# A change to a kernel

A Trainium2 kernel in raw Bass. Each change is traced through the code before it is run; then its result is given, and at the end why.

## The inputs

From the reference program:

~~~python
D_MODEL = 1024
BATCH = 1
SEQ = 512
DEPTH = 2
DEC_BATCH = 8
DEC_SEQ = 16
PAST_LEN = 256
CHUNK = 64
WINDOW = 128
WINDOW_CHUNKS = WINDOW // CHUNK
H_A = 8
KV_A = 2
G_A = H_A // KV_A
HD_A = 64
H_B = 8
Q_LORA = 384
KV_LORA = 256
NOPE_B = 64
ROPE_B = 32
HALF_B = ROPE_B // 2
V_B = 64
ROPE_THETA = 10000.0
N_BUCKETS = 32
MAX_DISTANCE = 128
D_FF = int(math.ceil(8 * D_MODEL / 3 / 256)) * 256
EPS = 1e-6
QBLOCK = 128
NEG = -1e30
SPLITS = [H_A * HD_A, KV_A * HD_A, KV_A * HD_A, Q_LORA, KV_LORA, ROPE_B, D_MODEL, D_MODEL]
D_IN = sum(SPLITS)
SPLIT_IDX = [int(i) for i in np.cumsum(SPLITS)[:-1]]
kernel_name = 'hybrid_swa_sink_mla_streaming_step'
_drawn_inputs = setup_inputs
def setup_inputs(seed: int = 0) -> dict:
    key = jax.random.key(seed)
    ks = jax.random.split(key, 24)
    def nrm(i, shape, scale):
        return jax.random.normal(ks[i], shape, jnp.float32) * scale
    wrows = min(WINDOW, PAST_LEN)
    return {
        'x_prompt': nrm(0, (BATCH, SEQ, D_MODEL), 1.0),
        'x_sample': nrm(1, (DEC_BATCH, DEC_SEQ, D_MODEL), 1.0),
        'cache_a_k': nrm(2, (DEPTH, DEC_BATCH, wrows, KV_A, HD_A), 1.0),
        'cache_a_v': nrm(3, (DEPTH, DEC_BATCH, wrows, KV_A, HD_A), 1.0),
        'cache_b_ckv': nrm(4, (DEPTH, DEC_BATCH, PAST_LEN, KV_LORA), 1.0),
        'cache_b_kpe': nrm(5, (DEPTH, DEC_BATCH, PAST_LEN, ROPE_B), 1.0),
        'rel_table': nrm(6, (N_BUCKETS, H_A), 0.5),
        'g_mix': 1.0 + nrm(7, (DEPTH, D_MODEL), 0.01),
        'w_in': nrm(8, (DEPTH, D_MODEL, D_IN), D_MODEL ** -0.5),
        'sink_a': nrm(9, (DEPTH, H_A), 0.5),
        'g_cq': 1.0 + nrm(10, (DEPTH, Q_LORA), 0.01),
        'w_uq': nrm(11, (DEPTH, Q_LORA, H_B * (NOPE_B + ROPE_B)), Q_LORA ** -0.5),
        'g_ckv': 1.0 + nrm(12, (DEPTH, KV_LORA), 0.01),
        'w_ukv': nrm(13, (DEPTH, KV_LORA, H_B * (NOPE_B + V_B)), KV_LORA ** -0.5),
        'w_oa': nrm(14, (DEPTH, H_A * HD_A, D_MODEL), (H_A * HD_A) ** -0.5),
        'w_ob': nrm(15, (DEPTH, H_B * V_B, D_MODEL), (H_B * V_B) ** -0.5),
        'w_out': nrm(16, (DEPTH, D_MODEL, D_MODEL), D_MODEL ** -0.5),
        'g_ffn': 1.0 + nrm(17, (DEPTH, D_MODEL), 0.01),
        'w_gate': nrm(18, (DEPTH, D_MODEL, D_FF), D_MODEL ** -0.5),
        'w_up': nrm(19, (DEPTH, D_MODEL, D_FF), D_MODEL ** -0.5),
        'w_down': nrm(20, (DEPTH, D_FF, D_MODEL), D_FF ** -0.5),
        'g_final': 1.0 + nrm(21, (D_MODEL,), 0.01),
    }
def setup_inputs(seed=0):
    import zlib
    import numpy as np
    out = dict(_drawn_inputs(seed))
    spreads = {}
    factors = {'g_mix': 5.52,
     'sink_a': 64.0,
     'g_cq': 8.0,
     'g_ckv': 5.74,
     'g_ffn': 5.419,
     'g_final': 30.078}
    for name, (base, spread) in spreads.items():
        noise = np.random.default_rng([zlib.crc32(name.encode()), seed]).standard_normal(out[name].shape)
        drawn = base * np.exp(spread * noise) if base else spread * noise
        out[name] = __import__('jax').numpy.asarray(drawn.astype(out[name].dtype))
    for name, factor in factors.items():
        out[name] = (out[name] * factor).astype(out[name].dtype)
    return out
~~~

## The kernel

This version passes the check below. Parts that the changes do not touch are left out, as marked.

~~~python
import math
from contextlib import ExitStack
import numpy as np
import concourse.bass as bass
from concourse import mybir
F32 = mybir.dt.float32
F32R = mybir.dt.float32r
ALU = mybir.AluOpType
ACT = mybir.ActivationFunctionType
AX = mybir.AxisListType
P = 128
D_MODEL, DEPTH = 1024, 2
SEQ, DEC_BATCH, DEC_SEQ, PAST = 512, 8, 16, 256
CHUNK, WINDOW = 64, 128
KV_A, G_A, HD_A = 2, 4, 64
H_B, NOPE, ROPE, V_B = 8, 64, 32, 64
Q_LORA, KV_LORA = 384, 256
# ... lines 18 to 22 left out
HALF = T // 2
KD = D_MODEL // P
KQ, KC = Q_LORA // P, KV_LORA // P
N_CHUNK = SEQ // CHUNK
N_QT = SEQ // P
# ... lines 28 to 32 left out
REL = 192
FF_PASSES = [5, 4, 4, 4, 5]
FF_LEAD = 4
PAIRS = D_FF // P - FF_LEAD
KH = KD // 2
A11, S2, A12, S3, S1, A22, S4 = range(7)
N_IN = 12
GATES = 2 * KD
GATES_A = 1 + N_CHUNK // 2 + DEC_BATCH // 4
GATE_B, GATE_SB = GATES_A, GATES_A + 6
# ... lines 43 to 46 left out
UNIT_OUT = UNIT_MERGE + KD
UNIT_FF = UNIT_OUT + KD
UNIT_DOWN = UNIT_FF + 2 * FF_LEAD
UNITS = UNIT_DOWN + KD * len(FF_PASSES)
# ... lines 51 to 57 left out
TILE_FF = TILE_OUT + KD
TILE_DOWN = TILE_FF + 2 * FF_LEAD
TILES = TILE_DOWN + KD * len(FF_PASSES)
AHEAD_RAW, AHEAD_HI = 4, 2
# ... lines 62 to 66 left out
J_A, J_SA, J_B, J_SB = 0, N_CHUNK, N_CHUNK + DEC_BATCH, N_CHUNK + DEC_BATCH + N_QT * H_B
# ... lines 68 to 160 left out
        self.kept, self.each, self.at = self.base, each, self.n
# ... lines 162 to 167 left out
def build(nc, io):
    with ExitStack() as ctx:
# ... lines 170 to 178 left out
        def sem(name):
            return ctx.enter_context(nc.semaphore(name))
# ... lines 181 to 184 left out
        w_hi, w_lo = keep("w_hi", [P, 2, KD * P], F32R), keep("w_lo", [P, 2, KD * P], F32R)
        ident, ones = keep("ident", [P, P]), keep("ones", [P, P])
        rope_cos, rope_sin, rope_sign = keep("rope_cos", [P, T]), keep("rope_sin", [P, T]), keep("rope_sign", [P, 1])
        rstd = keep("rstd", [P, T])
# ... lines 189 to 214 left out
        cvn = at("cvn", [P, DEC_BATCH, KV_LORA], F32, B0)
# ... lines 216 to 238 left out
        tmp = [at(f"tmp{i}", [P, T], F32, H0 + 4 * T * i) for i in range(3)]
# ... lines 240 to 253 left out
        act_hi, act_lo = at("act_hi", [P, n_act, T], F32R, A0), at("act_lo", [P, n_act, T], F32R, A0 + n_act * T * 4)
# ... lines 255 to 288 left out
        def part_source(i, o):
            if o in part_raw:
                return part_raw[o][:, :]
            unit, half = raw_part[o]
# ... lines 293 to 296 left out
        acc = ctx.enter_context(nc.psum_tensor("acc", [P, 2, 2, 512], F32))
        psS = ctx.enter_context(nc.psum_tensor("psS", [P, 2, 512], F32))
# ... lines 299 to 312 left out
        s_w_hi, s_w_lo, w_started = sem("w_hi_made"), sem("w_lo_made"), sem("unit_started")
        acc_full, s_evac = sem("acc_full"), sem("evacuated")
# ... lines 315 to 326 left out
        s_sprep, s_sprep_c = sem("sprep_done"), sem("sprep_copied")
        s_spread, s_kcopy = sem("kpe_spread"), sem("odd_keys_copied")
        s_qpe, s_cvn_zero = sem("q_pe_copied"), sem("new_values_cleared")
# ... lines 330 to 333 left out
        s_sig, s_mix, s_silu, s_act = sem("gate_tanh_done"), sem("mix_ready"), sem("silu_done"), sem("act_ready")
# ... lines 335 to 353 left out
        cache_out, new_out, y_out = sem("cache_rows_out"), sem("new_rows_out"), sem("y_out")
# ... lines 355 to 373 left out
        def _(sp):
            sp.dma_start(w_raw[:, 0, :], io["w"][0]).then_inc(w_loaded[0], 16)
            sp.dma_start(g_norm[:, :, :], io["g_norm"]).then_inc(g_loaded, 16)
            sp.dma_start(w_raw[:, 1, :], io["w"][1]).then_inc(w_loaded[1], 16)
            for k in range(KD // 2, KD):
                sp.dma_start(xT[:, k, :], io["xT"][:, k, :]).then_inc(x_loaded[k], 16)
            sp.dma_start(table[:, :], io["rel_table"]).then_inc(table_loaded, 16)
            sp.dma_start(onehot[:, :], io["onehot"]).then_inc(table_loaded, 16)
            def load(n, slot, cols=KD * P):
                sp.wait_ge(s_w_hi, n - 1)
                sp.wait_ge(s_w_lo, n - 1)
                sp.dma_start(w_raw[:, slot, 0:cols], io["w"][n][:, 0:cols]).then_inc(w_loaded[slot], 16)
            def pair_converted(now, unit):
                sp.wait_ge(s_sum, 4 * now + (4 if unit == 0 else 3))
                sp.wait_ge(s_part_lo, max(OPERAND[now, A11], OPERAND[now, A12]) if unit == 0 else OPERAND[now, A22])
            def load_pair(l, i, unit):
                r = raw_of(i)
                sp.dma_start(raw[r][:, unit, :], io["w_pairs"][l * PAIRS + i][:, unit, :]).then_inc(pair_loaded[r][unit], 16)
            def loads(l, first, count):
                with sp.Fori(0, count // 2) as i:
                    for s in range(2):
                        load(l * UNITS + i * 2 + (first + s), s)
            for n in range(2, AHEAD_RAW):
                load(n, n % 2)
            for name, t in (("g_cq", g_cq), ("g_ckv", g_ckv), ("sink_p", sink_p), ("sink_s", sink_s)):
                sp.dma_start(t[:, :, :], io[name]).then_inc(const_loaded, 16)
            sp.dma_start(ident[:, :], io["ident"]).then_inc(const_loaded, 16)
            for name, t in (("rope_cos", rope_cos), ("rope_sin", rope_sin), ("rope_sign", rope_sign)):
                sp.dma_start(t[:, :], io[name]).then_inc(const_loaded, 16)
# ... lines 403 to 422 stand in the diff
                for n in range(N_IN + 2, UNIT_UQ + 3):
                    load(l * UNITS + n, n % 2)
                    if n - 3 >= N_IN:
                        store_gate(n - 3 - N_IN)
                    if n == N_IN + 6:
                        wait_alone(sp, s_kpe, l + 1)
                        sp.wait_ge(s_evac, l * TILES + (CREDIT + N_IN))
                        sp.wait_ge(s_ckv, l * KC + KC)
                        sp.dma_start(io["new_k"][l], kT[:, :]).then_inc(new_out, 16)
                        sp.dma_start(io["new_v"][l], vT[:, :]).then_inc(new_out, 16)
                        sp.dma_start(io["new_ckv"][l], ckvT[:, :, :]).then_inc(new_out, 16)
                        sp.dma_start(io["new_kpe"][l], kpeT[NOPE:QK_B, :]).then_inc(new_out, 16)
                for n in range(UNIT_UQ + 3, UNIT_GB + 2):
                    load(l * UNITS + n, n % 2)
                    if n == UNIT_UQ + 3:
                        sp.wait_ge(s_q, l * 2 + 2)
                        for half in range(2):
                            sp.dma_start(io["turned"][l, half], tmp[half][:, :]).then_inc(q_stored, 16)
                    elif n == UNIT_UQ + 4:
                        sp.wait_ge(new_out, l * 64 + 64)
                        sp.wait_ge(q_stored, l * 32 + 32)
                        for half in range(2):
                            sp.dma_start(qB[NOPE + 16 * half:NOPE + 16 * (half + 1), :, :],
                                         io["turned"][l, half].rearrange("(h i) t -> i h t", i=16)).then_inc(q_moved, 16)
                    if n == UNIT_GB:
                        sp.wait_ge(acc_full, l * TILES + TILE_UK)
                        sp.dma_start(kB[NOPE:QK_B, :, :], kpeT[NOPE:QK_B, 0:SEQ].unsqueeze(1).to_broadcast([ROPE, H_B, SEQ])
                                     ).then_inc(s_spread, 16)
                sp.wait_ge(s_evac, l * TILES + (CREDIT + TILE_MERGE))
                sp.dma_start(w_ukT[:, :, :], io["w_ukT"][l]).then_inc(heads_loaded, 16)
# ... lines 453 to 456 left out
                for b in range(DEC_BATCH):
                    s = b % 4
                    if b >= 4:
                        sp.wait_ge(s_scored, l * JOBS + (J_SB + b - 3))
                    sp.dma_start(cb_t[:, s, :, 0:PAST], io["cb_t"][l * DEC_BATCH + b]).then_inc(bcache_loaded[s], 16)
                    sp.dma_start(cb_p[0:ROPE, s, 0:PAST], io["cb_p"][l * DEC_BATCH + b]).then_inc(bcache_loaded[s], 16)
                    if b == 0 or b >= 4:
                        sp.wait_ge(s_pv, l * JOBS + (J_SB + b - 3 if b else J_SB))
                    sp.dma_start(cb_v[:, s, :, :], io["cb_v"][l * DEC_BATCH + b]).then_inc(bvalues_loaded[s], 16)
                    if b == 3:
                        sp.wait_ge(s_sprep, l * 8 + 4)
                        sp.dma_start(w_uv[:, :, :], io["w_uv"][l]).then_inc(uv_loaded, 16)
# ... lines 469 to 473 left out
                def gates_back(c):
# ... lines 475 to 478 left out
                    for q in range(2):
                        sp.wait_ge(gates_stored[q], l * (8 * GATES) + 16 * (c + 1))
                        sp.dma_start(tmp[2 * (c % 2) + q][:, :], io["gates"][l * GATES + (2 * c + q)]).then_inc(gates_in[c % 2], 16)
# ... lines 482 to 496 left out
                for i in range(PAIRS):
                    for u in range(2):
                        if i == 0 or (i > 1 and turn_of(i - 1) is not None):
                            sp.wait_ge(s_w_hi, l * UNITS + (plain - 1 + u))
                            sp.wait_ge(s_w_lo, l * UNITS + (plain - 1 + u))
                        elif i == 1:
                            sp.wait_ge(acc_full, l * TILES + TILE_DOWN)
# ... lines 504 to 510 left out
                if l < DEPTH - 1:
                    for n in range(AHEAD_RAW):
                        load(l * UNITS + (UNITS + n), n % 2)
            for n, (a, b) in enumerate(DVE_Y):
                sp.wait_ge(s_y, n + 1)
                sp.dma_start(io["yT"][:, a:b, :], xT[:, a:b, :]).then_inc(y_out, 16)
            sp.wait_ge(y_out, 16 * (len(DVE_Y) + len(POOL_Y)))
            sp.wait_ge(new_out, 4 * 16 * DEPTH)
            sp.wait_ge(cache_out, 32)
        @block.gpsimd
        def _(pool):
            pool.memset(eps[:, :], EPS).then_inc(consts_made, 1)
            def lows(first, count):
                with pool.Fori(0, count // 2) as i:
                    for s in range(2):
# ... lines 526 to 534 stand in the diff
                now = l * PAIRS + i
                if i == 0:
                    pool.wait_ge(s_nlo, nlo_count(l, 2, 4))
                src = raw[raw_of(i)]
                a11, a12 = src[:, 0, 0:KH * P], src[:, 0, KH * P:KD * P]
                a21, a22 = src[:, 1, 0:KH * P], src[:, 1, KH * P:KD * P]
                for u in range(2):
                    pool.wait_ge(pair_loaded[raw_of(i)][u], 16 * RAW_USE[now])
                for n, (o, x, y, op) in enumerate(((S1, a21, a22, ALU.add), (S2, part_raw[S1][:, :], a11, ALU.subtract),
                                                   (S3, a11, a21, ALU.subtract), (S4, a12, part_raw[S2][:, :], ALU.subtract))):
# ... lines 545 to 549 left out
            for l in range(DEPTH):
                first = 2 if l == 0 else 0
                lows(l * UNITS + first, UNIT_FF + 2 - first)
                for n in range(2, 2 * FF_LEAD):
                    low(l * UNITS + (UNIT_FF + n))
                for i in range(PAIRS):
                    sums(l, i)
# ... lines 557 to 563 stand in the diff
                pool.tensor_tensor(xT[:, k, :], xT[:, k, :], rstd[:, :], ALU.mult).then_inc(s_y_pool, 1)
# ... lines 565 to 578 stand in the diff
                now = l * PAIRS + i
                made[0] += 1
                assert made[0] == OPERAND[now, o]
                if o in part_raw:
                    act.wait_ge(s_sum, 4 * now + 1 + (S1, S2, S3, S4).index(o))
                else:
                    unit = raw_part[o][0]
                    act.wait_ge(pair_loaded[raw_of(i)][unit], 16 * RAW_USE[now])
                if i > 0:
                    act.wait_ge(s_product, PRODUCT[now - 1, o])
                elif o == A11:
                    act.wait_ge(acc_full, l * TILES + TILE_FF)
                else:
                    act.wait_ge(acc_full, l * TILES + TILE_DOWN)
# ... lines 593 to 595 left out
            def p1_copy(l, i):
# ... lines 597 to 600 left out
                act.activation(half_p1[(i + 1) % 2][:, 0:HALF], bank_a[bank_set(i)], ACT.Copy).then_inc(s_p1, 1)
            def silu_first(l, i):
                now = l * PAIRS + i
                act.wait_ge(s_act, l * (D_FF // P) + (FF_LEAD + i))
# ... lines 605 to 609 left out
            def act_high(l, i):
                act.wait_ge(s_times, l * PAIRS + i + 1)
                act.activation(two(act_hi[:, act_block(i), :]), halves(0), ACT.Copy).then_inc(s_ahi, 1)
# ... lines 613 to 622 left out
            def lead_root(l):
# ... lines 624 to 626 left out
                sqt.fire(act.activation(rstd5[:, :], psU[:, 1, 0:T // P], ACT.Sqrt, bias=eps[:, 0:1], scale=1.0 / D_MODEL))
                act.wait_ge(s_lead_spread, l + 1)
                act.activation(two(rstd[:, :]), psS[:, :, 0:HALF], ACT.Copy).then_inc(s_lead_copied, 1)
                high(l, UNIT_FF + 2)
            def lead_silu(l, t):
                act.wait_ge(s_evac, l * TILES + (CREDIT + TILE_FF + 2 * t + 1))
                act.activation(half_p1[0][:, :], half_p1[0][:, :], ACT.Silu).then_inc(s_silu, 1)
            def lead_high(l, t):
                act.wait_ge(s_evac, l * TILES + (CREDIT + TILE_FF + 2 * t + 2))
                act.activation(act_hi[:, t, :], half_p1[0][:, :], ACT.Copy).then_inc(s_ahi, 1)
            def lead_pairs(l):
                norm_high(l, 0)
                lead_silu(l, 0)
                mixed_high(l, 0)
# ... lines 641 to 659 stand in the diff
                part_high(l, 0, A12)
                part_high(l, 0, S3)
                p1_copy(l, 0)
                part_high(l, 0, S1)
                lead_high(l, 3)
                part_high(l, 0, A22)
                part_high(l, 0, S4)
            def cycle(l, i):
                turn, last = turn_of(i), i == PAIRS - 1
                if i > 0:
                    p1_copy(l, i)
                    part_high(l, i, S1)
                    part_high(l, i, A22)
                if turn is not None:
                    high(l, UNIT_DOWN + KD * turn, cols=FF_PASSES[turn] * P)
                elif not last:
# ... lines 676 to 686 stand in the diff
                    part_high(l, i + 1, S2)
# ... lines 688 to 701 stand in the diff
                act.dma_start(xT[:, k, :], io["xT"][:, k, :]).then_inc(x_loaded[k], 16)
            def first_hi(n):
                act.wait_ge(w_loaded[n], 16)
                act.activation(w_hi[:, n, :], w_raw[:, n, :], ACT.Copy).then_inc(s_w_hi, 1)
            def first_square(k):
# ... lines 707 to 730 left out
            def turn(l, j, pieces):
# ... lines 732 to 735 left out
            def out_copy(l, j, dst, src):
                act.wait_ge(s_pv, l * JOBS + (j + 1))
                act.activation(dst, src, ACT.Copy).then_inc(s_o, 1)
# ... lines 739 to 779 left out
            def jobs(l, first, last, exp, turn, out, lead):
                exp(l, first)
                for j in range(first, last):
# ... lines 783 to 789 left out
                    else:
                        out(l, j - 1)
                        if gate_ended(j - 1) is not None:
                            sigmoid(l, gate_ended(j - 1))
                    if gate_started(j) is not None:
                        high(l, gate_unit(gate_started(j)) + 1)
                out(l, last - 1)
                if gate_ended(last - 1) is not None:
                    sigmoid(l, gate_ended(last - 1))
            for l in range(DEPTH):
                sqr.layer(l)
                sqt.layer(l)
                for m in range(N_IN):
                    if m == 0:
                        act.wait_ge(acc_full, l * TILES + 1)
                        high(l, AHEAD_HI)
# ... lines 806 to 814 stand in the diff
                        if m == 2:
                            act.wait_ge(s_cq_scaled, l * 2 + 2)
                        else:
                            act.wait_ge(s_evac, l * TILES + (CREDIT + m))
                        sqr.fire(act.activation(sq[:, (m - 1) % 2, :], cq_raw[:, m - 1, :], ACT.Square))
                    elif m == 4:
                        act.wait_ge(stat_done, l * 4 + 2)
                    if m in (4, 5):
                        act.wait_ge(s_evac, l * TILES + (CREDIT + m))
                        sqr.fire(act.activation(sum_c[:, :] if m == 4 else sq[:, 1, :], ckvT[:, m - 4, :], ACT.Square))
                    if m == 6:
                        root(l, 2, psU, rstd_c, KV_LORA)
                    if 1 < m < N_IN - 1:
                        high(l, m + AHEAD_HI)
# ... lines 829 to 840 left out
                for t, (u, block_) in enumerate(UQ_AT):
                    if block_ == 0:
                        high(l, UNIT_UQ + u + 1)
                    if t >= 2:
                        act.wait_ge(acc_full, l * TILES + (TILE_UQ + t + 1))
# ... lines 846 to 848 left out
                for c in range(H_B // 2):
                    act.wait_ge(acc_full, l * TILES + (TILE_UK + c + 1))
                    act.activation(kB[0:NOPE, 2 * c + 1, :], acc[NOPE:P, c % 2, 0, :], ACT.Copy).then_inc(s_kcopy, 1)
# ... lines 852 to 854 left out
                for r in range(8):
                    if r == 4:
                        high(l, gate_unit(GATE_SB) + 2)
                    act.wait_ge(s_sprep, l * 8 + (r + 1))
# ... lines 859 to 864 left out
                    else:
                        if r == 4:
                            act.wait_ge(s_cvn_zero, l + 1)
# ... lines 868 to 871 left out
                act.activation(obT[:, :, SEQ:T], free3(psS[:, 0, :]), ACT.Copy).then_inc(s_obs_c, 1)
# ... lines 873 to 882 left out
                for c in range(KD):
                    high(l, UNIT_OUT + c + AHEAD_HI)
                    act.wait_ge(s_evac, l * TILES + (CREDIT + TILE_OUT + c + 1))
# ... lines 886 to 894 left out
                unit, tile = UNIT_DOWN + KD * p, TILE_DOWN + KD * p
                if True:
                    if l == DEPTH - 1:
                        n_k = n
                        act.wait_ge(s_warm, DEPTH * 4)
                        act.activation(warm[:, :], eps[:, :], ACT.Sqrt).then_inc(s_warm, 1)
                        for c in range(KD):
                            if c < KD - 2:
                                high(l, unit + c + 2, cols=n_k * P)
                            for n, (t0, t1) in enumerate([(0, T)] if c < KD - 1 else [(0, CUT), (CUT, T)]):
                                if c < KD - 1:
                                    act.wait_ge(s_evac, l * TILES + (CREDIT + tile + c + 1))
# ... lines 907 to 909 left out
                                    act.wait_ge(s_final_add, c - 2)
                                act.activation(sum_x[:, t0:t1] if c == 0 else sq[:, c % 2, t0:t1], xT[:, c, t0:t1],
                                               ACT.Square).then_inc(s_final_sq, 1)
                            if c < KD - 1:
                                act.activation(xT[:, c, :], xT[:, c, :], ACT.Copy,
# ... lines 915 to 928 stand in the diff
            act.wait_ge(s_tokens, 1)
            act.activation(rstd5[:, :], psU[:, 1, 0:T // P], ACT.Sqrt, bias=eps[:, 0:1], scale=1.0 / D_MODEL).then_inc(s_tok_root, 1)
            act.activation(xT[:, KD - 1, :], xT[:, KD - 1, :], ACT.Copy, scale=g_norm[:, 2 * DEPTH, KD - 1:KD]).then_inc(s_xg, 1)
            act.wait_ge(s_spread_again, 1)
            act.activation(two(rstd[:, :]), acc2(0), ACT.Copy).then_inc(spread_copied, 1)
            for n, k in enumerate(POOL_Y):
                act.wait_ge(s_y_pool, n + 1)
                act.dma_start(io["yT"][:, k, :], xT[:, k, :]).then_inc(y_out, 16)
        @block.tensor
        def _(pe):
            def unit_ready(n):
                pe.wait_ge(s_w_lo, n + 1)
            def tile_free(m):
                pe.wait_ge(s_evac, m + 1)
            def reduce_sum(src, dst):
# ... lines 944 to 1063 left out
            def gate_blocks(l, g, blocks):
                if blocks[0] == 0:
                    if g > 0:
                        pe.wait_ge(s_gate_evac, l * GATES + (g if gate_acc(g) == gate_acc(g - 1) else g - 1))
                for k in blocks:
                    slot = gate_unit(g, k) % 2
                    new = k == 0 or gate_unit(g, k) != gate_unit(g, k - 1)
                    if new:
                        unit_ready(l * UNITS + gate_unit(g, k))
                    whi, wlo = w_hi[:, slot, k * P:(k + 1) * P], w_lo[:, slot, k * P:(k + 1) * P]
                    for w, x, s0, s1 in ((whi, h_hi, k == 0, False), (whi, h_lo, False, False), (wlo, h_hi, False, k == KD - 1)):
                        for half in range(2):
                            last = pe.matmul(acc[:, gate_acc(g), half, 0:HALF], w, x[:, k, half * HALF:(half + 1) * HALF],
                                             start=s0, stop=s1)
                            if new:
                                last.then_inc(w_started, 1)
                                new = False
                if blocks[-1] == KD - 1:
                    last.then_inc(gate_full, 1)
            def jobs(l, first, last, score, turn, pv, ahead, lead, blocks):
# ... lines 1084 to 1089 left out
                for j in range(first, last):
# ... lines 1091 to 1097 left out
                    if n > before:
                        gate_blocks(l, g, range(k + before, k + n))
                    if j + 1 < last:
                        turn(l, j + 1)
            def head_jobs(l):
                for j in range(J_B, J_B + 4):
                    score_b(l, j)
                gate_blocks(l, GATE_B, range(KD))
                turn_b(l, J_B)
                for j in range(J_B, J_SB, 2):
                    for e in (j, j + 1):
                        if j + 4 < J_SB:
                            score_b(l, e + 4)
                        g, k, n = gate_part(e) or (0, 0, 0)
                        if n:
# ... lines 1113 to 1118 stand in the diff
            def pair(l, i, unit, tile_, hi, lo, n_k, last_wait=None):
                for s in range(2):
                    u, m = l * UNITS + (unit + s), l * TILES + (tile_ + s)
                    if i is not None:
                        u, m = u + i * 2, m + i * 2
                    unit_ready(u)
                    tile_free(m)
                    passes(tile_ + s, s, [(k, hi[:, k, :], lo[:, k, :]) for k in range(n_k)], True, last_wait)
            def token_sums(src, first, last_, start, stop):
                for j in range(first, last_):
                    out = pe.matmul(psU[:, 1, j:j + 1], src[:, j * P:(j + 1) * P], ones[:, 0:1], start=start and j == first,
                                    stop=stop, skip_group_check=True)
                return out
            def first_pair(l, unit, tile_, h_seen, sums):
                for s in range(2):
                    unit_ready(l * UNITS + (unit + s))
                    tile_free(l * TILES + (tile_ + s))
                    for k in range(KD):
# ... lines 1137 to 1147 left out
                        for w, x, s0, s1 in ((w_hi, h_hi, k == 0, False), (w_hi, h_lo, False, False), (w_lo, h_hi, False, k == KD - 1)):
                            for half in range(2):
                                last = pe.matmul(acc[:, s, half, 0:HALF], w[:, s, k * P:(k + 1) * P],
                                                 x[:, k, half * HALF:(half + 1) * HALF], start=s0, stop=s1)
                                if s0 and half == 0:
                                    last.then_inc(w_started, 1)
                    last.then_inc(acc_full, 1)
            def lead_block(l, s, k, h_seen):
# ... lines 1156 to 1160 left out
                for w, x, s0, s1 in ((w_hi, h_hi, k == 0, False), (w_hi, h_lo, False, False), (w_lo, h_hi, False, k == KD - 1)):
                    for half in range(2):
                        last = pe.matmul(acc[:, s, half, 0:HALF], w[:, s, k * P:(k + 1) * P],
                                         x[:, k, half * HALF:(half + 1) * HALF], start=s0, stop=s1)
                        if s0 and half == 0:
                            last.then_inc(w_started, 1)
                if k == KD - 1:
                    last.then_inc(acc_full, 1)
# ... lines 1169 to 1191 left out
            def passes(m, slot, blocks, starts, last_wait=None, between=None):
                for a, (bi, xh, xl) in enumerate(blocks):
                    final = a == len(blocks) - 1
                    if last_wait is not None and final:
                        pe.wait_ge(*last_wait)
                    if between is not None and a == len(blocks) // 2:
                        between()
                    whi, wlo = w_hi[:, slot, bi * P:(bi + 1) * P], w_lo[:, slot, bi * P:(bi + 1) * P]
                    for w, x, s0, s1 in ((whi, xh, a == 0, False), (whi, xl, False, False), (wlo, xh, False, final)):
                        for half in range(2):
                            last = pe.matmul(acc[:, m % 2, half, 0:HALF], w, x[:, half * HALF:(half + 1) * HALF],
                                             start=s0, stop=s1)
                            if starts:
                                last.then_inc(w_started, 1)
                                starts = False
                last.then_inc(acc_full, 1)
            def down(l, p):
                unit, tile_ = UNIT_DOWN + KD * p, TILE_DOWN + KD * p
# ... lines 1210 to 1219 stand in the diff
                products[0] += 1
                assert products[0] == PRODUCT[now, o]
                first, second = slice(0, HALF), slice(HALF, T)
                out, xh, xl, cols, fresh = {
                    A11: (bank_a[y], b11_hi, b11_lo, first, True), A12: (bank_a[y], b2_hi, b2_lo, first, False),
# ... lines 1225 to 1227 left out
                if o == A11 and i == 0:
                    pe.wait_ge(s_evac, l * TILES + (CREDIT + TILE_DOWN - 1))
# ... lines 1230 to 1232 left out
                elif o == A11 and now >= 2:
                    pe.wait_ge(s_silu_a, now - 1)
                    pe.wait_ge(s_last_two, now - 1)
                    if y == 0:
                        pe.wait_ge(s_evac, l * TILES + (CREDIT + TILE_DOWN + KD * sum(1 for j in range(i) if turn_of(j) is not None)))
                elif o == S1 and i == 0:
                    pe.wait_ge(s_evac, l * TILES + (CREDIT + TILE_DOWN))
# ... lines 1240 to 1248 left out
                for k in range(KH):
                    whi, wlo = part_hi[o][:, k * P:(k + 1) * P], part_lo[o][:, k * P:(k + 1) * P]
# ... lines 1251 to 1253 left out
            def last_tiles(l, unit, tile_, n_k):
# ... lines 1255 to 1261 left out
                for part, (t0, t1) in enumerate([(0, CUT), (CUT, T)]):
                    for k in range(n_k):
                        whi, wlo = w_hi[:, s, k * P:(k + 1) * P], w_lo[:, s, k * P:(k + 1) * P]
# ... lines 1265 to 1268 left out
            for l in range(DEPTH):
# ... lines 1270 to 1312 left out
                for c in range(H_B // 2):
# ... lines 1314 to 1319 left out
                    for k in range(KC):
                        b = c * KC + k
                        whi, wlo = w_hi[:, ks, b * P:(b + 1) * P], w_lo[:, ks, b * P:(b + 1) * P]
                        for w, x, s0, s1 in ((whi, c_hi, k == 0, False), (whi, c_lo, False, False), (wlo, c_hi, False, k == KC - 1)):
                            last = pe.matmul(acc[:, m % 2, 0, :], w, x[:, k, :], start=s0, stop=s1)
                            if s0 and c == 0:
                                last.then_inc(w_started, 1)
                    last.then_inc(acc_full, 1)
                unit_ready(l * UNITS + (UNIT_UKV + 1))
                for t in range(N_QT):
                    m = TILE_UV + t
                    tile_free(T0 + m)
                    if t < 2:
                        pe.wait_ge(s_kcopy, l * (H_B // 2) + (H_B // 2 - 1 + t))
                    for k in range(KC):
                        whi, wlo = w_hi[:, vs, k * 512:(k + 1) * 512], w_lo[:, vs, k * 512:(k + 1) * 512]
                        xh, xl = c_hi[:, k, t * P:(t + 1) * P], c_lo[:, k, t * P:(t + 1) * P]
                        for x, w, s0, s1 in ((xh, whi, k == 0, False), (xh, wlo, False, False), (xl, whi, False, k == KC - 1)):
                            last = pe.matmul(acc[:, m % 2, 0, :], x, w, start=s0, stop=s1)
                            if s0 and t == 0:
                                last.then_inc(w_started, 1)
                    last.then_inc(acc_full, 1)
                pe.wait_ge(q_moved, l * 32 + 32)
# ... lines 1343 to 1349 stand in the diff
                    for a in range(KC):
                        for hh in range(2):
                            h = 2 * r + hh
                            col = (2 * a + hh) * P
                            last = pe.matmul(bank[r][:, col:col + P], w_ukT[:, h, a * P:(a + 1) * P], qB[0:NOPE, h, SEQ:T],
                                             start=True, stop=True, skip_group_check=True)
                    last.then_inc(s_sprep, 1)
                gate_blocks(l, GATE_SB, range(4, 6))
                pe.wait_ge(s_qpe, l + 1)
                for r in range(4):
# ... lines 1360 to 1365 left out
                    last.then_inc(s_sprep, 1)
# ... lines 1367 to 1426 left out
        def _(dve):
# ... lines 1428 to 1441 left out
            qr = signal("q", s_q, 2)
# ... lines 1443 to 1450 left out
            def then(s, ins, alone=False):
                v = s.fire(ins)
                if alone:
                    wait_alone(dve, s.sem, v)
                else:
                    dve.wait_ge(s.sem, v)
# ... lines 1457 to 1635 left out
            def mix_rows(l, k):
                n, src, dst = (l * KH + k) * 3, rows[k % 2], mixed[k % 2]
# ... lines 1638 to 1720 left out
            def cycle(l, i, down_tile):
                turn, last = turn_of(i), i == PAIRS - 1
# ... lines 1723 to 1764 left out
            for l in range(DEPTH):
# ... lines 1766 to 1799 left out
                for j in range(4):
# ... lines 1801 to 1803 left out
                    for dst, half, t0, t1, q, sg in ((qA_p[:, 0:cut, j, :], 0, 0, HALF, CHUNK, chain),
                                                     (qA_p[:, cut:, j, :], 1, 0, SEQ - HALF, CHUNK, chain),
                                                     (qA_s[:, :, j, :], 1, SEQ - HALF, HALF, DEC_SEQ, evac)):
                        then(sg, dve.tensor_tensor(
                            dst, acc[:, m % 2, half, t0:t1].rearrange("p (c q) -> p c q", q=q),
                            rstd[:, half * HALF + t0:half * HALF + t1].rearrange("p (c q) -> p c q", q=q), ALU.mult))
# ... lines 1810 to 1818 left out
                jobs(l, J_A, J_B, window_step, 0)
                for half in range(2):
                    m = TILE_UQ + half
                    fill(l, m)
                    then(chain, dve.scalar_tensor_tensor(two(tmp[2 * half][:, :]), acc2(m), SCALE_B, two(rope_cos[:, :]),
# ... lines 1824 to 1836 stand in the diff
                    then(evac, dve.tensor_copy(kB[0:NOPE, 2 * c, :], acc[0:NOPE, m % 2, 0, :]))
                for t in range(N_QT):
                    m = TILE_UV + t
                    fill(l, m)
                    then(evac, dve.tensor_copy(vB[:, t, :], acc[:, m % 2, 0, :]))
                jobs(l, J_B, J_SB, lat_step, GATE_B)
                then(chain, dve.memset(q_pe[:, :, :, :].rearrange("p b h q -> p (b h q)"), 0.0))
                then(qpe, dve.tensor_copy(q_pe[0:ROPE, :, :, :].rearrange("p b h q -> p h b q"),
# ... lines 1845 to 1855 stand in the diff
                    osp.fire(dve.tensor_tensor(o_lo[:, k, :], o_all[:, k, :], o_hi[:, k, :], ALU.subtract))
                gate_out(l, GATES - 1)
                wait_alone(dve, s_osplit, l * 8 + 8)
                with dve.Fori(0, KD // 2) as i:
                    each = {"evac": 4, "mix": 2, "chain": 4}
                    for name, n in each.items():
                        sig[name].enter(i, n)
                    for cc in range(2):
                        pair = tmp[2 * cc:2 * cc + 2]
                        dve.wait_ge(gates_in[cc], l * (16 * KD) + i * 32 + 32)
                        for q in range(2):
                            dve.wait_ge(acc_full, l * TILES + i * 4 + (TILE_MERGE + 2 * cc + q + 1))
                            then(evac, dve.scalar_tensor_tensor(two(pair[q][:, :]), two(pair[q][:, :]), 1.0, acc2(q),
                                                                ALU.add, ALU.mult))
# ... lines 1870 to 1876 left out
                def residual(c, m, k_sq, g, seen=None):
# ... lines 1878 to 1884 left out
                    dve.wait_ge(s_hhi, seen)
# ... lines 1886 to 1893 left out
                tile_, unit = TILE_DOWN + KD * p, UNIT_DOWN + KD * p
# ... lines 1895 to 1925 left out
def _rope_tables():
    pos = np.concatenate([np.arange(SEQ), np.tile(PAST + np.arange(DEC_SEQ), DEC_BATCH)]).astype(np.float32)
    half = ROPE // 2
# ... lines 1929 to 1934 left out
def _weight_units(w_in, w_uq, w_ukv, w_oa, w_ob, w_out, w_gate, w_up, w_down):
# ... lines 1936 to 1939 left out
    for l in range(DEPTH):
        n = l * UNITS
        wi = w_in[l].reshape(KD, P, -1)
        cols = [cut[3] + P * j + np.arange(P) for j in range(KQ)] + [cut[4] + P * j + np.arange(P) for j in range(KC)]
# ... lines 1944 to 1958 left out
        half = ROPE // 2
# ... lines 1960 to 1999 left out
def kernel(x_prompt, x_sample, cache_a_k, cache_a_v, cache_b_ckv, cache_b_kpe, rel_table, g_mix, w_in, sink_a,
# ... lines 2001 to 2040 left out
    io = {k: nc.dram_tensor(f"in_{k}", v.shape, F32, kind="ExternalInput").ap() for k, v in arrays.items()}
    io |= {k: nc.dram_tensor(f"out_{k}", v, F32, kind="ExternalOutput").ap() for k, v in outs.items()}
    io["rel_rows"] = nc.dram_tensor("rel_rows", (8, CHUNK * REL), F32, kind="Internal").ap()
    io["turned"] = nc.dram_tensor("turned", (DEPTH, 2, P, T), F32, kind="Internal").ap()
    io["gates"] = nc.dram_tensor("gates", (DEPTH * GATES, P, T), F32, kind="Internal").ap()
# ... lines 2046 to 2064 left out
~~~

## The check

Each version is built for the chip and then run in the instruction-level simulator with its race detector on. The run must end, and the outputs must be finite and agree with the reference within bounds. A version can fail by a data race, a semaphore race, a deadlock, NaN or inf, wrong values, a read of memory that it has not written, or a refusal by the build. The simulator fills memory that was never written with NaN and refuses most reads of bytes that still belong to an earlier tile. The race detector takes semaphore waits and drains, with what follows from them, as order. Queue order serves between TensorE's matmuls and transposes, except in the row-tile case below; on another engine it does not order a compute instruction's write after an earlier compute instruction's read, whatever the distance. It also counts as data races, when nothing orders them, two engines on one PSUM bank and 32-partition quadrant, reads included; two matmuls from different row tiles of one tiling mode into one bank and quadrant; and two Pool instructions in which different Q7 cores both read or both write the same 16 partitions, the cores being counted from each operand's start partition. A wait on an engine's compute instruction covers its earlier compute instructions. Most reads of SBUF or PSUM bytes last written under another tensor's name are refused, padding included.

## Change 1, to the kernel above

~~~diff
--- before.py
+++ after.py
@@ -403,20 +403,23 @@
             sp.wait_ge(rel_copied, 1)
             sp.dma_start(io["rel_rows"].rearrange("h (q r) -> h q r", r=REL),
                          rel_row[:, :].unsqueeze(1).to_broadcast([8, CHUNK, REL])).then_inc(rel_stored, 16)
+            load(AHEAD_RAW, AHEAD_RAW % 2)
             sp.wait_ge(rel_stored, 16)
             for h in range(8):
                 bands = io["rel_rows"][h, CHUNK - 1:CHUNK - 1 + CHUNK * (REL - 1)].rearrange("(q r) -> q r", r=REL - 1)
                 hh = h % 2
                 sp.dma_start(bias_p[hh * CHUNK:(hh + 1) * CHUNK, h // 2, :], bands[:, 0:WINDOW]).then_inc(bias_loaded, 16)
                 sp.dma_start(bias_s[h * DEC_SEQ:(h + 1) * DEC_SEQ, :], bands[0:DEC_SEQ, 0:KEYS_A]).then_inc(bias_loaded, 16)
-            sp.dma_start(io["old_k"], io["cache_k"][:, DEC_SEQ:, :]).then_inc(cache_out, 16)
-            sp.dma_start(io["old_v"], io["cache_v"][:, DEC_SEQ:, :]).then_inc(cache_out, 16)
             for l in range(DEPTH):
-                loads(l, AHEAD_RAW, 4)
+                for n in range(AHEAD_RAW + (1 if l == 0 else 0), AHEAD_RAW + 4):
+                    load(l * UNITS + n, n % 2)
                 sp.wait_ge(s_evac, l * TILES + (CREDIT + 1))
                 sp.dma_start(ka_c[:, :, :], io["ka_c"][l]).then_inc(acache_loaded, 16)
                 sp.dma_start(va_c[0:SEEN, :, :], io["va_c"][l]).then_inc(acache_loaded, 16)
                 loads(l, AHEAD_RAW + 4, N_IN - 6)
+                if l == 0:
+                    sp.dma_start(io["old_k"], io["cache_k"][:, DEC_SEQ:, :]).then_inc(cache_out, 16)
+                    sp.dma_start(io["old_v"], io["cache_v"][:, DEC_SEQ:, :]).then_inc(cache_out, 16)
                 def store_gate(g):
                     sp.wait_ge(s_sig, l * GATES + (g + 1))
                     sp.dma_start(io["gates"][l * GATES + g], gate[:, g % 2, :]).then_inc(gates_stored[g % 2], 16)
@@ -526,9 +529,12 @@
                         pool.wait_ge(s_w_hi, i * 2 + (first + s + 1))
                         pool.wait_ge(w_started, i * 2 + (first + s))
                         pool.tensor_tensor(w_lo[:, s, :], w_raw[:, s, :], w_hi[:, s, :], ALU.subtract).then_inc(s_w_lo, 1)
-            def low(n, cols=KD * P):
+            def low(n, cols=KD * P, tiles_done=None):
                 pool.wait_ge(s_w_hi, n + 1)
-                pool.wait_ge(w_started, n)
+                if tiles_done is None:
+                    pool.wait_ge(w_started, n)
+                else:
+                    pool.wait_ge(acc_full, tiles_done)
                 pool.tensor_tensor(w_lo[:, n % 2, 0:cols], w_raw[:, n % 2, 0:cols], w_hi[:, n % 2, 0:cols],
                                    ALU.subtract).then_inc(s_w_lo, 1)
             def sums(l, i):
@@ -557,7 +563,8 @@
                     turn = turn_of(i) if i < PAIRS - 1 else len(FF_PASSES) - 1
                     if turn is not None:
                         for c in range(KD):
-                            low(l * UNITS + UNIT_DOWN + KD * turn + c, FF_PASSES[turn] * P)
+                            low(l * UNITS + UNIT_DOWN + KD * turn + c, FF_PASSES[turn] * P,
+                                l * TILES + TILE_DOWN + KD * turn if c == 1 else None)
             pool.wait_ge(s_xg, KD)
             pool.wait_ge(spread_copied, 1)
             for n, k in enumerate(POOL_Y):
@@ -565,14 +572,17 @@
         @block.scalar
         def _(act):
             sqr, sqt = Signal(s_sq, 5 + 2 * KD, KD), Signal(s_sqrt, 4)
-            def high(l, k, i=None, each=0, cols=KD * P):
+            def high(l, k, i=None, each=0, cols=KD * P, tiles_done=None):
                 slot, pair = k % 2, k // 2
                 loaded = l * (16 * UNITS // 2) + 16 * (pair + 1)
                 used = l * UNITS + k
                 if i is not None:
                     loaded, used = loaded + i * (8 * each), used + i * each
                 act.wait_ge(w_loaded[slot], loaded)
-                act.wait_ge(w_started, used)
+                if tiles_done is None:
+                    act.wait_ge(w_started, used)
+                else:
+                    act.wait_ge(acc_full, l * TILES + tiles_done)
                 act.activation(w_hi[:, slot, 0:cols], w_raw[:, slot, 0:cols], ACT.Copy).then_inc(s_w_hi, 1)
             made = [0]
             def part_high(l, i, o):
@@ -641,19 +651,19 @@
                 high(l, UNIT_FF + 3)
                 norm_high(l, 1)
                 lead_high(l, 0)
+                high(l, UNIT_FF + 4)
                 mixed_high(l, 1)
-                high(l, UNIT_FF + 4)
                 lead_silu(l, 1)
                 norm_high(l, 2)
+                high(l, UNIT_FF + 5)
                 mixed_high(l, 2)
-                high(l, UNIT_FF + 5)
                 lead_high(l, 1)
+                high(l, UNIT_FF + 6)
                 norm_high(l, 3)
                 mixed_high(l, 3)
-                high(l, UNIT_FF + 6)
                 lead_silu(l, 2)
+                high(l, UNIT_FF + 7)
                 part_high(l, 0, A11)
-                high(l, UNIT_FF + 7)
                 lead_high(l, 2)
                 lead_silu(l, 3)
                 part_high(l, 0, S2)
@@ -676,11 +686,14 @@
                     part_high(l, i + 1, A11)
                 if i > 0:
                     part_high(l, i, S4)
+                if turn is not None:
+                    high(l, UNIT_DOWN + KD * turn + 1, cols=FF_PASSES[turn] * P, tiles_done=TILE_DOWN + KD * turn)
+                if i > 0:
                     silu_second(l, i - 1)
                     act_high(l, i - 1)
                 silu_first(l, i)
                 if turn is not None:
-                    for c in range(1, KD):
+                    for c in range(2, KD):
                         high(l, UNIT_DOWN + KD * turn + c, cols=FF_PASSES[turn] * P)
                     part_high(l, i + 1, A11)
                 if not last:
@@ -688,14 +701,17 @@
                     part_high(l, i + 1, A12)
                     part_high(l, i + 1, S3)
                 else:
-                    for c in range(2):
-                        high(l, UNIT_DOWN + KD * (len(FF_PASSES) - 1) + c, cols=FF_PASSES[-1] * P)
+                    p = len(FF_PASSES) - 1
+                    high(l, UNIT_DOWN + KD * p, cols=FF_PASSES[p] * P)
+                    high(l, UNIT_DOWN + KD * p + 1, cols=FF_PASSES[p] * P, tiles_done=TILE_DOWN + KD * p)
                     silu_second(l, i)
                     act_high(l, i)
-            def root(l, k, src, dst, n):
+            def root(l, k, src, dst, n, unit=None):
                 if l * 4 + k > 0:
                     act.wait_ge(s_warm, l * 4 + k)
                 act.activation(warm[:, :], eps[:, :], ACT.Sqrt).then_inc(s_warm, 1)
+                if unit is not None:
+                    high(l, unit)
                 act.wait_ge(stat_done, l * 4 + (k + 1))
                 sqt.fire(act.activation(two(dst[:, :]), src[:, :, 0:HALF], ACT.Sqrt, bias=eps[:, 0:1], scale=1.0 / n))
             for k in range(KD // 2):
@@ -806,9 +822,8 @@
                         for j in range(2):
                             act.wait_ge(acc_full, l * TILES + (j + 1))
                             act.activation(two(cq_raw[:, j, :]), acc2(j), ACT.Copy).then_inc(s_evac, 1)
-                        root(l, 0, psS, rstd, D_MODEL)
+                        root(l, 0, psS, rstd, D_MODEL, 1 + AHEAD_HI)
                     elif m == 1:
-                        high(l, m + AHEAD_HI)
                         act.wait_ge(s_cq_scaled, l * 2 + 1)
                         sqr.fire(act.activation(sum_c[:, :], cq_raw[:, 0, :], ACT.Square))
                     elif m in (2, 3):
@@ -915,14 +930,12 @@
                                                scale=g_norm[:, 2 * DEPTH, c:c + 1]).then_inc(s_xg, 1)
                     else:
                         for c in range(KD):
-                            if c < KD - 1:
-                                high(l, unit + c + 2, cols=(n if c < KD - 2 else KD) * P)
+                            high(l, unit + c + 2, cols=(n if c < KD - 2 else KD) * P)
                             act.wait_ge(s_evac, l * TILES + (CREDIT + tile + c + 1))
                             if c >= 3:
                                 act.wait_ge(s_h, l * 2 * KD + (2 * KD + c - 1))
                             next_high(l * 2 + 2, c)
                             sqr.fire(act.activation(sum_x[:, :] if c == 0 else sq[:, c % 2, :], xT[:, c, :], ACT.Square))
-                        high(l, unit + KD + 1)
                 if l < DEPTH - 1:
                     sqr.done()
                     sqt.done()
@@ -1113,6 +1126,8 @@
                             gate_blocks(l, g, range(k, k + n))
                         if e == j:
                             turn_b(l, j + 1)
+                    if J_SB - 8 <= j < J_SB - 2:
+                        gate_blocks(l, GATE_SB, [(j - J_SB + 8) // 2])
                     pv_heads(l, j)
                     if j + 2 < J_SB:
                         turn_b(l, j + 2)
@@ -1210,10 +1225,33 @@
                 seen = l * (D_FF // P) + sum(FF_PASSES[:p + 1])
                 wait_alone(pe, s_act, seen - 1)
                 whole = p < len(FF_PASSES) - 1 or l < DEPTH - 1
-                with pe.Fori(0, KD // 2 - (0 if whole else 1)) as i:
-                    pair(l, i, unit, tile_, act_hi, act_lo, FF_PASSES[p], (s_act, seen))
+                if p == len(FF_PASSES) - 1:
+                    two_tiles(l, unit, tile_, FF_PASSES[p], seen)
+                    with pe.Fori(0, KD // 2 - (1 if whole else 2)) as i:
+                        pair(l, i, unit + 2, tile_ + 2, act_hi, act_lo, FF_PASSES[p])
+                else:
+                    with pe.Fori(0, KD // 2) as i:
+                        pair(l, i, unit, tile_, act_hi, act_lo, FF_PASSES[p], (s_act, seen))
                 if not whole:
                     last_tiles(l, unit + KD - 2, tile_ + KD - 2, FF_PASSES[p])
+            def two_tiles(l, unit, tile_, n_k, seen):
+                for s, blocks in ((0, range(n_k - 1)), (1, range(2)), (0, range(n_k - 1, n_k)), (1, range(2, n_k))):
+                    if blocks[0] == 0:
+                        unit_ready(l * UNITS + unit + s)
+                        tile_free(l * TILES + tile_ + s)
+                    elif s == 0:
+                        pe.wait_ge(s_act, seen)
+                    for k in blocks:
+                        whi, wlo = w_hi[:, s, k * P:(k + 1) * P], w_lo[:, s, k * P:(k + 1) * P]
+                        for w, x, s0, s1 in ((whi, act_hi, k == 0, False), (whi, act_lo, False, False),
+                                             (wlo, act_hi, False, k == n_k - 1)):
+                            for half in range(2):
+                                last = pe.matmul(acc[:, s, half, 0:HALF], w, x[:, k, half * HALF:(half + 1) * HALF],
+                                                 start=s0, stop=s1)
+                                if k == 2 * s and w is whi and x is act_hi and half == 0:
+                                    last.then_inc(w_started, 1)
+                    if blocks[-1] == n_k - 1:
+                        last.then_inc(acc_full, 1)
             products = [0]
             def product(l, i, o):
                 now, y = l * PAIRS + i, bank_set(i)
@@ -1343,7 +1381,7 @@
                 pe.wait_ge(s_spread, l * 16 + 16)
                 pe.wait_ge(s_kcopy, l * (H_B // 2) + H_B // 2)
                 head_jobs(l)
-                gate_blocks(l, GATE_SB, range(4))
+                gate_blocks(l, GATE_SB, [3])
                 pe.wait_ge(heads_loaded, l * 16 + 16)
                 pe.wait_ge(s_o, l * O_GROUPS + O_SB)
                 for r in range(4):
@@ -1824,13 +1862,15 @@
                                                          ALU.mult, ALU.mult))
                     then(evac, dve.scalar_tensor_tensor(two(tmp[2 * half + 1][:, :]), acc2(m), rope_sign[:, 0:1],
                                                         two(rope_sin[:, :]), ALU.mult, ALU.mult))
-                then(qr, dve.tensor_tensor(tmp[0][:, :], tmp[0][:, :], tmp[3][:, :], ALU.subtract))
-                then(qr, dve.tensor_tensor(tmp[1][:, :], tmp[1][:, :], tmp[2][:, :], ALU.add))
                 dve.wait_ge(new_out, l * 64 + 64)
                 for c in range(H_B // 2):
                     m = TILE_UQ + 2 + c
                     fill(l, m)
                     then(evac, dve.tensor_scalar(two(qB[0:NOPE, 2 * c, :]), acc2(m)[0:NOPE], SCALE_B, None, ALU.mult))
+                    if c == 0:
+                        then(qr, dve.tensor_tensor(tmp[0][:, :], tmp[0][:, :], tmp[3][:, :], ALU.subtract))
+                    if c == 1:
+                        then(qr, dve.tensor_tensor(tmp[1][:, :], tmp[1][:, :], tmp[2][:, :], ALU.add))
                 for c in range(H_B // 2):
                     m = TILE_UK + c
                     fill(l, m)
@@ -1845,11 +1885,11 @@
                                           qB[r, :, SEQ:T].rearrange("p h (b q) -> p h b q", q=DEC_SEQ)))
                 for r0, r1 in ((ROPE, 2 * ROPE), (2 * ROPE, P)):
                     then(chain, dve.memset(cb_p[r0:r1, :, :].rearrange("p s k -> p (s k)"), 0.0))
-                dve.wait_ge(s_sprep, l * 8 + 4)
-                dve.memset(cvn[:, :, :].rearrange("p b n -> p (b n)"), 0.0).then_inc(s_cvn_zero, 1)
                 dve.wait_ge(s_pv, l * JOBS + J_SB)
                 for b in range(3):
                     new_columns(l, b)
+                dve.wait_ge(s_sprep, l * 8 + 4)
+                dve.memset(cvn[:, :, :].rearrange("p b n -> p (b n)"), 0.0).then_inc(s_cvn_zero, 1)
                 jobs(l, J_SB, JOBS, lat_step, GATE_SB)
                 for k in range(8):
                     dve.wait_ge(s_ohi, l * 8 + (k + 1))
~~~

### Trace

1. Hunks in the diff's order.
- SP: `load(4)` moves before the `rel_stored` wait, layer loads are unrolled, and the `old_k`/`old_v` copies move later.
- Pool: `low` gains `tiles_done` (`acc_full`), used at c == 1 of each down pass.
- ACT: `high` gains `tiles_done`.
- ACT: `lead_pairs` moves highs FF+4..FF+7 earlier.
- ACT: `cycle` moves high c=1 before `silu_second`; in the last cycle it already stood there and gains `tiles_done`.
- ACT: `root` takes a `unit`, so high(3) moves inside it.
- ACT: at the layer's end, high(unit+9) moves into c=7.
- PE: blocks 0..2 of `GATE_SB` enter `head_jobs`.
- PE: `two_tiles` serves the last down pass.
- DVE: the two `qr` operations move after c=0 and c=1; the `cvn` memset moves after `new_columns`.

2. SP loads. For l=0, `load(4)` is followed by 5, 6, 7; for l=1 the loop runs 4..7. `loads(l, 8, 6)` gives 8..13 and the next loop starts at `N_IN + 2` = 14, so each unit is loaded once.
Can `load(4)` block the bias rows that its own wait needs? It needs `s_w_hi` and `s_w_lo` at 3, so unit 2 must be converted. ACT's `high(l, AHEAD_HI)` needs `acc_full` 1, and Pool's low needs `w_started` 2. Identity, rope and constants are issued before this point, and the printed waits on unit 2 do not name the bias. The cache copies still give `cache_out` 32.

3. `tiles_done` as protection of slot 1. For pass p, unit+1 replaces unit-1, which served tile `TILE_DOWN + KD*p - 1`. The wait is `acc_full >= l*TILES + TILE_DOWN + KD*p`, reached on the last matmul of that tile. `acc_full` is incremented by a tile's last matmul, while products count `s_product`. Matmuls complete in program order, as the Trainium skill's tensor engine page states, so every read of `w_hi[:,1]` and `w_lo[:,1]` is over. Pool still waits for `s_w_hi` n+1 before its low.

4. Could Strassen operands lie in `w_hi[:,1]`, now written before the down pass starts? `w_hi` is a `keep` tensor. `part_high` for pair i+1 is queued beside the down pass and, apart from the wait for its source, waits only for `s_product` of the pair before when i > 0. Operands there would already have raced with the down weights. This argues for separate bytes; the part addresses are left out.

5. `cycle`'s new high c=1 also needs `w_loaded[1]`. SP's `pair_converted(now, 1)` wants `s_sum` 4*now+3 and `s_part_lo` of A22. ACT has already issued S1, A22 and S4 of pair i when this high is reached. Whether the A22 low precedes every `s_silu` wait of its engine depends on left-out lines of the DVE cycle. No printed line makes a cycle. The previous pass's tiles are complete without this ACT high, because their own highs came earlier.

6. `two_tiles`, n_k = 5. PE order is tile 0 blocks 0..3; tile 1 blocks 0..1; tile 0 block 4; tile 1 blocks 2..4. `wait_alone(pe, s_act, seen - 1)` covers blocks 0..3, and the third group waits for `s_act` `seen`.
Is `w_started` too early for slot 0? Tile 1 increments at `k == 2 * s`, k=2, after tile 0's block 4. Unit+2's high into slot 0 waits for unit+2 starts, so it comes after tile 0's reads.
Does PE deadlock on `unit_ready(unit+1)`? Its high and low now wait for old tiles, not for tile 0's start, and `high` precedes `silu_second(l, i)` and `act_high(l, i)` in the last cycle. This leaves no cycle through `unit_ready(unit+1)`.
Starts are k == 0 and stops k == 4, in separate `acc[:, s]` banks. `acc_full` rises for tile 0 first. Loops then do 3 pairs at l=0 (8 tiles), and 2 pairs plus `last_tiles` at l=1 (8 tiles). The final-layer ACT path supplies c=2..7, so every unit has one high.

7. `lead_pairs`. high(FF+4) needs FF+3 started, hence `tile_free(FF+3)` and tile FF+1 evacuated; `lead_high(0)` already waited for two tiles. high(FF+5) follows `lead_silu(1)`, covering tile FF+2. high(FF+6) follows `lead_high(1)`, covering FF+3. high(FF+7) follows `lead_silu(2)`, covering FF+4. Each start's evacuation condition is therefore met by an earlier ACT wait.

8. `root` with unit 3. high(3) waits for unit 2's start. Unit 2 was made by `high(l, AHEAD_HI)`, and its tile needs tile 0's evacuation, done by the two `cq_raw` copies just before. Any PE wait between `lead_pair` and unit 2 is not printed. The Sqrt itself is not a visible requirement.

9. Layer end. For c=6 the high is next unit 0; for c=7 next unit 1, waiting for next unit 0's start. That needs tile 6 evacuated and the first h block. `next_high` for c=0..6 is already issued, and the start increments on k=0, so tile 7's h block is not needed. The count is unchanged: one high moved from after the loop.

10. `GATE_SB` = 13. `j` = J_SB-8, J_SB-6, J_SB-4 give blocks 0, 1, 2; then `[3]`, then 4 and 5: each once and in order. Block 0 alone carries the `s_gate_evac` wait (13 or 12) and `start`. Gate `GATE_B` is complete before the loop; gates 8..12 need 40 blocks in up to 32 jobs.
Would gate 12 still be open at J_SB-8? `gate_part` and `gate_acc` are left out. The insert sits after both jobs' gate parts of that trip, leaving 26 jobs; two blocks a job would use 20. Whether the chosen bank holds scores then is likewise unprinted. This is the largest open risk, but no shown line makes an overlap.

11. `qr`. Both results are now behind `new_out`, issued by SP before the UQ loads. SP waits for `s_q` after `load(UNIT_UQ + 3)`, and the 6 UQ tiles with 3 k-blocks each fit three units at two tiles a unit. Tiles 2 and 3 then use UNIT_UQ+1, already loaded, so SP's wait does not starve DVE. `then` still waits for each product of `tmp[2]` and `tmp[3]`. ACT writes odd qB heads without a printed `s_q` wait, which argues against overlap with `tmp`, though the addresses are unseen.

12. `cvn`. The memset keeps `s_sprep` 4 directly before it and now also follows `s_pv` J_SB. ACT's r=4 waits for `s_cvn_zero`; PE's first four sprep groups do not depend on it. `new_columns` loses its preceding `s_sprep` wait, but SP loads the same `cb_t` slots 0..3 with no printed `s_sprep` wait, and `s_pv` J_SB still precedes it.

13. Weighing: no certain fault follows from the printed lines. The riskiest new access is `GATE_SB` block 0 inside `head_jobs`, guarded by `pe.wait_ge(s_gate_evac, ...)` and `unit_ready`. If it fails, a stalled gate or early weight wait would show as a deadlock, with a bank race second. The forecast is a pass.

Verdict before the run: it passes the check (chance of passing: 66 in 100).

### Result

The version passed the check.

## Why change 1 passed

A near version failed with a data race:

~~~text
RaceCondition: Single-core race (core 0)
READ(w_hi_53) without proper synchronization with prior op WRITE(w_hi_53) which is Activation instruction #605, but this READ is only synchronized with Activation instructions through #604.
Prior Instruction I-3531 : ACT Activation wait:S[unit_started]>=92 out=[dt.float32r@w_hi_53_set:[[2048, 128], [1, 640]]] in=[dt.float32@w_raw_52_set:[[2048, 128], [1, 640]], 0, 1, 0] func=ActivationFunctionType.Copy  update:S[w_hi_made]++1
[cut]
~~~

From that version to this one:

~~~diff
--- before.py
+++ after.py
@@ -1236,22 +1236,21 @@
                     last_tiles(l, unit + KD - 2, tile_ + KD - 2, FF_PASSES[p])
             def two_tiles(l, unit, tile_, n_k, seen):
-                for blocks in (range(n_k - 1), range(n_k - 1, n_k)):
-                    for s in range(2):
-                        if blocks[0] == 0:
-                            unit_ready(l * UNITS + unit + s)
-                            tile_free(l * TILES + tile_ + s)
-                        elif s == 0:
-                            pe.wait_ge(s_act, seen)
-                        for k in blocks:
-                            whi, wlo = w_hi[:, s, k * P:(k + 1) * P], w_lo[:, s, k * P:(k + 1) * P]
-                            for w, x, s0, s1 in ((whi, act_hi, k == 0, False), (whi, act_lo, False, False),
-                                                 (wlo, act_hi, False, k == n_k - 1)):
-                                for half in range(2):
-                                    last = pe.matmul(acc[:, s, half, 0:HALF], w, x[:, k, half * HALF:(half + 1) * HALF],
-                                                     start=s0, stop=s1)
-                                    if s0 and half == 0:
-                                        last.then_inc(w_started, 1)
-                        if blocks[-1] == n_k - 1:
-                            last.then_inc(acc_full, 1)
+                for s, blocks in ((0, range(n_k - 1)), (1, range(2)), (0, range(n_k - 1, n_k)), (1, range(2, n_k))):
+                    if blocks[0] == 0:
+                        unit_ready(l * UNITS + unit + s)
+                        tile_free(l * TILES + tile_ + s)
+                    elif s == 0:
+                        pe.wait_ge(s_act, seen)
+                    for k in blocks:
+                        whi, wlo = w_hi[:, s, k * P:(k + 1) * P], w_lo[:, s, k * P:(k + 1) * P]
+                        for w, x, s0, s1 in ((whi, act_hi, k == 0, False), (whi, act_lo, False, False),
+                                             (wlo, act_hi, False, k == n_k - 1)):
+                            for half in range(2):
+                                last = pe.matmul(acc[:, s, half, 0:HALF], w, x[:, k, half * HALF:(half + 1) * HALF],
+                                                 start=s0, stop=s1)
+                                if k == 2 * s and w is whi and x is act_hi and half == 0:
+                                    last.then_inc(w_started, 1)
+                    if blocks[-1] == n_k - 1:
+                        last.then_inc(acc_full, 1)
             products = [0]
             def product(l, i, o):
~~~

`two_tiles` holds back tile 0's last block until `s_act` reaches `seen`, so slot 0 of `w_hi` is still needed after tile 1 has begun. ACT rewrites slot 0 for the unit two later under `act.wait_ge(w_started, used)`. The start signal of tile 1's unit therefore stands for "all reads of tile 0's slot are past". The line that keeps this true is `if k == 2 * s and w is whi and x is act_hi and half == 0:`. For s=1 it fires at k=2, in the group `(1, range(2, n_k))`, after `(0, range(n_k - 1, n_k))`. Matmuls complete in program order, as the Trainium skill's tensor engine page says.

The near version ran blocks 0 to 3 of both tiles first, and incremented under `if s0 and half == 0`, so at tile 1's k=0. Tile 0's block 4 was still to come. Its message shows an ACT Copy of 640 columns (5 × 128, the last pass's width) into `w_hi` after `unit_started` reached 92, and a read covered only through ACT #604, not the writer #605. The message does not name the reading instruction; likely it is tile 0's block-4 matmul. In the kernel before the change, `pair` called `passes` with all blocks of a tile before the next tile's start, which protected slot 0. The deciding rule comes from the code and the message.

On a chip. No chip run of this version is shown, and a pass in the simulator leaves that open.

The trace in hindsight. Step 6 decided it: it put tile 1's increment at k=2, after tile 0's block 4, so slot 0 is released only when its reads are past. That is the very point on which the near version failed.

Recounted: tiles 2 + 6 = 8 and 2 + 4 + 2 = 8, `GATE_SB` = 7 + 6 = 13, 40 blocks over at most 32 jobs, and 26 jobs by the end of the J_SB-8 trip.

Steps 4, 5, 8, 10, 11 and 12 leaned on left-out lines or a guess. The pass settles, for the simulator, step 10's doubt about the gate's bank and step 11's about overlap with `tmp`. Step 13 ranked the `GATE_SB` insert above `two_tiles`, where the near version broke.

To carry over. When a matmul order is split so that an earlier tile's last block runs after the next tile has begun, check that the signal which frees the earlier tile's weight slot is raised only at or after the last read of that slot.
